# A change to a kernel

A Trainium2 kernel in raw Bass. Each change is traced through the code before it is run; then its result is given, and at the end why.

## The inputs

From the reference program:

~~~python
D_MODEL = 1024
BATCH = 1
SEQ = 2048
DEPTH = 1
CHUNK = 64
Q_BLOCK = 128
MLA_HEADS = 8
MLA_NOPE = 64
MLA_ROPE = 32
MLA_V = 64
MLA_Q_RANK = 256
MLA_KV_RANK = 128
ROPE_THETA = 10000.0
D_MLA = MLA_HEADS * MLA_V
HG_HEADS = 4
HG_DK = 128
HG_DV = 128
D_HG = HG_HEADS * HG_DV
D_MIX = D_MLA + D_HG
IN_SIZES = (MLA_Q_RANK, MLA_KV_RANK, MLA_ROPE, HG_HEADS * HG_DK, HG_HEADS * HG_DV, HG_HEADS * HG_DK, HG_HEADS * HG_DV)
IN_COLS = sum(IN_SIZES)
N_GROUPS = 4
EXPERTS_PER_GROUP = 8
N_EXPERTS = N_GROUPS * EXPERTS_PER_GROUP
TOP_K = 2
D_EXPERT = 512
MOE_BLOCK = 128
RMS_EPS = 1e-6
LN_EPS = 1e-5
ALPHA = (2.0 * DEPTH) ** 0.25
BETA = (8.0 * DEPTH) ** -0.25
kernel_name = "hybrid_mla_hgrn2_hiermoe_deepnorm"
~~~

The reference program's inputs, by name, type and shape:

~~~text
x: float32 [1, 2048, 1024]
positions: int32 [1, 2048]
w_in: float32 [1, 1024, 2464]
q_norm_g: float32 [1, 256]
w_uq: float32 [1, 256, 768]
kv_norm_g: float32 [1, 128]
w_ukv: float32 [1, 128, 1024]
mla_out_g: float32 [1, 512]
hg_lb_logits: float32 [2, 512]
hg_norm_g: float32 [1, 128]
w_out: float32 [1, 1024, 1024]
ln1_g: float32 [1, 1024]
ln1_b: float32 [1, 1024]
w_router_group: float32 [1, 1024, 4]
b_router_group: float32 [1, 4]
w_router_expert: float32 [1, 1024, 32]
b_router_expert: float32 [1, 32]
w1: float32 [1, 32, 1024, 512]
w3: float32 [1, 32, 1024, 512]
w2: float32 [1, 32, 512, 1024]
ln2_g: float32 [1, 1024]
ln2_b: float32 [1, 1024]
~~~

## The kernel

This version passes the check below. Parts that the changes do not touch are left out, as marked.

~~~python
from contextlib import ExitStack
import numpy as np
import concourse.bass as bass
from concourse import mybir
F32 = mybir.dt.float32
I32 = mybir.dt.int32
U32 = mybir.dt.uint32
F32R = mybir.dt.float32r
ALU = mybir.AluOpType
ACT = mybir.ActivationFunctionType
AX = mybir.AxisListType.X
P = 128
SEQ, DM = 2048, 1024
KT = DM // P
# ... lines 15 to 18 left out
NG, EPG = 4, 8
NE = NG * EPG
DE = 512
NT = SEQ // P
# ... lines 23 to 47 left out
LATE = 4
EARLY = (NT - LATE) // 2
CHOOSE, PLACE = 21, 16
# ... lines 51 to 56 left out
        self.op, self.cell, self.sem = op, cell, sem
# ... lines 58 to 64 left out
def since(eng, sem, count):
    if not isinstance(count, int) or count > 0:
        eng.wait_ge(sem, count)
# ... lines 68 to 121 left out
def phase_a(nc, t, d):
    with ExitStack() as ctx:
        sb = lambda name, shape, dt=F32: ctx.enter_context(nc.sbuf_tensor(name, shape, dt))
        sems = []
        def sem(name):
            sems.append(nc.alloc_semaphore(name))
            return sems[-1]
        psum = lambda name: ctx.enter_context(nc.psum_tensor(name, [P, 512], F32))
# ... lines 130 to 159 left out
        PAIR = ((B[0], B[1]), (U[0], U[1]))
# ... lines 161 to 187 left out
        with nc.Block() as block:
# ... lines 189 to 384 left out
            def _(act):
# ... lines 386 to 417 left out
                def span(m, last):
# ... lines 419 to 452 left out
                    for i in range(2):
                        act.wait_ge(k_turned, m * 2 + 1 + i)
                        nc.scalar.copy(kt[:, i], heads(U[2 + i])).then_inc(kt_ready, 1)
# ... lines 456 to 464 left out
                def raws(j):
                    first, second = PAIR[j % 2]
# ... lines 467 to 470 left out
                    for n in range(2):
                        b = first[:, n * SPAN:(n + 1) * SPAN]
                        nc.scalar.copy(raw(j, n), b).then_inc(c_raw, 1)
                        nc.scalar.square(csq[:, j % 2, n, :], b).then_inc(c_sq, 1)
                    act.wait_ge(c_done, 2 * j + 2)
                    nc.scalar.copy(raw(j, 2), second[:, 0:SPAN]).then_inc(c_raw, 1)
                    nc.scalar.square(csq[:, j % 2, 2, :], second[:, 0:SPAN]).then_inc(c_sq, 1)
                    nc.scalar.copy(t["krp"][:, j * SPAN:(j + 1) * SPAN], second[:, SPAN:2 * SPAN]).then_inc(kr_ready, 1)
# ... lines 479 to 500 left out
            def _(v):
                def x_part(l):
                    for n in range(2):
                        at = slice(n * (KT // 2), (n + 1) * (KT // 2))
                        v.wait_ge(xh_ready, l * 2 + 1 + n)
                        v.tensor_tensor(xl[0][:, at], xt[:, at], xh[0][:, at].bitcast(F32), ALU.subtract).then_inc(xl_ready, 1)
                def split_half(part, w, k, n):
                    v.wait_ge(w_hi, part * 2 + 1 + k // (KT // 2))
                    lo = wl[w][:, k:k + KT // 2, 0:n]
                    v.tensor_tensor(lo, lo.bitcast(F32), wh[w][:, k:k + KT // 2, 0:n].bitcast(F32), ALU.subtract).then_inc(w_lo, 1)
# ... lines 511 to 513 left out
                def split_c():
                    for k in range(0, KT, KT // 2):
# ... lines 516 to 519 left out
                        v.tensor_tensor(wh["f"][:, at, W_F:W_KR + P], wl["f"][:, at, shared].bitcast(F32), wh["f"][:, at, shared].bitcast(F32),
                                        ALU.subtract).then_inc(w_lo, 1)
                bounds = [0]
                def step(ins):
                    bounds[0] += 1
                    ins.then_inc(bound, 1)
                    v.wait_ge(bound, bounds[0])
# ... lines 527 to 545 left out
                def span(m, last):
# ... lines 547 to 575 left out
                    v.tensor_tensor(lmx[:, :, 1:NC + 1], b4[:, :, :, C - 1], b4[:, :, :, C // 2 - 1], ALU.subtract).then_inc(carry, 1)
# ... lines 577 to 584 left out
                    v.tensor_tensor(bc, bc, mid, ALU.subtract).then_inc(centred, 1)
# ... lines 586 to 718 left out
def phase_b(nc, t, d):
    with ExitStack() as ctx:
        sb = lambda name, shape, dt=F32: ctx.enter_context(nc.sbuf_tensor(name, shape, dt))
        t["spent"] = []
        def sem(name):
            t["spent"].append(nc.alloc_semaphore(name))
            return t["spent"][-1]
        psum = lambda name, n=512: ctx.enter_context(nc.psum_tensor(name, [P, n], F32))
# ... lines 727 to 749 left out
        exp_done = sem("exp_done"); turned = sem("turned"); t_hi = sem("t_hi"); t_lo = sem("t_lo"); weighed = sem("weighed")
# ... lines 751 to 765 left out
        with nc.Block() as block:
# ... lines 767 to 791 left out
            def _(pe):
# ... lines 793 to 850 left out
                def turn(u):
# ... lines 852 to 859 left out
                    ins.then_inc(turned, 1)
# ... lines 861 to 879 left out
                def fold(n):
                    pe.wait_ge(o_copied, n + 1)
                    for i in range(2):
                        ins = pe.matmul(O[n % 2][:, 2 * P + i * VD:2 * P + (i + 1) * VD], oT[:, n % 2, i * P:(i + 1) * P], t["stack"][:],
                                        start=True, stop=True)
                    ins.then_inc(o_folded, 1)
# ... lines 886 to 902 left out
            def _(act):
                for c in range(4):
                    act.wait_ge(folded, c + 1)
                    for x in range(2):
                        half = slice(64 - 64 * x, 128 - 64 * x)
                        nc.scalar.copy(kh[half, x, c * 512:(c + 1) * 512], S[c][half, :]).then_inc(rope_copied, 1)
                def copy(p):
                    kind, h, c = p
                    m, at = PREP_NO[p], slice(c * 512, (c + 1) * 512)
                    b = S[S_AT["prep", p] % 4]
                    act.wait_ge(prep, m + 1)
                    if kind == "q":
                        half, no = slice(h % 2 * 64, h % 2 * 64 + 64), chunk_no(p)
                        if no >= 2:
                            act.wait_ge(q_lo, no - 1)
                        nc.scalar.copy(qst[half, no % 2], b[half, :]).then_inc(q_copied, 1)
                    elif kind == "k":
                        for x in range(2):
                            half = slice(x * 64, x * 64 + 64)
                            nc.scalar.copy(kh[half, key_slot(h + x), at], b[half, :]).then_inc(k_copied, 1)
                    else:
                        for x in range(2):
                            nc.scalar.copy(vs[:, (h + x) % 3, 4 * c:4 * c + 4, 0:VD],
                                           b[:].rearrange("p (i x c) -> p x i c", i=4, x=2)[:, x]).then_inc(v_hi, 1)
                def round_q(p):
# ... lines 928 to 930 left out
                    nc.scalar.copy(qh[:, no % QRING], qst[:, no % 2]).then_inc(q_hi, 1)
                def exp(n, i, j):
                    w, tile = width(n, i, j), 2 * n + i
                    if j == 0:
                        act.wait_ge(nmx_ready, tile + 1)
                        if n >= 2:
                            act.wait_ge(turned, UNIT_AT[n - 1])
# ... lines 938 to 941 left out
                def cast(u):
                    act.wait_ge(turned, u + 1)
# ... lines 944 to 946 left out
                    nc.scalar.copy(ph[:, u % RING, 0:w], T[u % NTB][:, 0:w]).then_inc(t_hi, 1)
                def copy_o(n):
# ... lines 949 to 951 left out
                    nc.scalar.copy(oT[:, n % 2], O[n % 2][:, 0:2 * P]).then_inc(o_copied, 1)
# ... lines 953 to 977 left out
            def _(pool):
                for no in range(NQC):
                    pool.wait_ge(q_hi, no + 1)
                    nc.gpsimd.tensor_tensor(ql[:, no % QRING], qst[:, no % 2], qh[:, no % QRING].bitcast(F32), ALU.subtract).then_inc(q_lo, 1)
# ... lines 982 to 987 left out
            def _(v):
# ... lines 989 to 991 left out
                def rope_rest(c):
                    for x in range(2):
                        half, at = slice(64 - 64 * x, 128 - 64 * x), slice(c * 512, (c + 1) * 512)
                        v.wait_ge(rope_copied, 2 * c + 1 + x)
                        v.tensor_tensor(kl[half, x, at], S[c][half, :], kh[half, x, at].bitcast(F32), ALU.subtract).then_inc(rope_lo, 1)
# ... lines 997 to 1014 left out
                def split_k(p):
                    kind, h, c = p
                    at, b = slice(c * 512, (c + 1) * 512), S[S_AT["prep", p] % 4]
                    for x in range(2):
                        half = slice(x * 64, x * 64 + 64)
                        v.wait_ge(k_copied, K_AT[PREP_NO[p]] + 1 + x)
                        v.tensor_tensor(kl[half, key_slot(h + x), at], b[half, :], kh[half, key_slot(h + x), at].bitcast(F32),
                                        ALU.subtract).then_inc(k_lo, 1)
                def split_v(p):
# ... lines 1024 to 1026 left out
                    for x in range(2):
                        rows = vs[:, (h + x) % 3, 4 * c:4 * c + 4]
                        v.tensor_tensor(rows[:, :, VD:2 * VD], b[:].rearrange("p (i x c) -> p x i c", i=4, x=2)[:, x],
                                        rows[:, :, 0:VD].bitcast(F32), ALU.subtract).then_inc(v_lo, 1)
# ... lines 1031 to 1050 left out
                def rest(u):
                    w = len(pair_halves(*UNITS[u])) * P
                    v.wait_ge(t_hi, u + 1)
                    v.tensor_tensor(pl[:, u % RING, 0:w], T[u % NTB][:, 0:w], ph[:, u % RING, 0:w].bitcast(F32),
                                    ALU.subtract).then_inc(t_lo, 1)
# ... lines 1056 to 1061 left out
                def divide(n):
# ... lines 1063 to 1067 left out
                    v.tensor_tensor(a[:, n % 4], O[n % 2][:, 2 * P:2 * P + 2 * VD].rearrange("p (i c) -> p i c", i=2),
                                    rin[:, both].unsqueeze(2).broadcast_to([P, 2, VD]), ALU.mult).then_inc(a_ready, 1)
# ... lines 1070 to 1085 left out
def choose(v, go, t, s, pair, w):
    logits = t["lg"][:, pair, :]
# ... lines 1088 to 1108 left out
def ranked(v, go, t, s, ranks, w):
    for i in range(w):
        go(v.tensor_tensor(s["rk"][:, i], ranks[:, 0, i], t["carry"][:], ALU.add))
        go(v.tensor_tensor(t["carry"][:], ranks[:, 1, i], t["carry"][:], ALU.add))
def spots(v, go, t, s, pair, w):
    four = lambda a: a.unsqueeze(3).broadcast_to([P, 2, w, P])
    go(v.tensor_tensor(s["pr"][:], t["oh"][:, :, pair, :], s["rk"][:].unsqueeze(1).broadcast_to([P, 2, w, NE]), ALU.mult))
# ... lines 1116 to 1122 left out
    go(v.tensor_copy(t["q"][:, :, pair], s["qq"][:]))
    go(v.tensor_tensor(t["at_row"][:, :, pair, :], t["rows"][:, R_BLOCK:R_BLOCK + P].unsqueeze(1).unsqueeze(1).broadcast_to([P, 2, w, P]),
                       four(s["sl"][:]), ALU.is_equal))
    go(v.tensor_tensor(t["at_tok"][:, :, pair, :], t["at_row"][:, :, pair, :].bitcast(F32),
                       t["token"][:, pair].unsqueeze(1).unsqueeze(3).broadcast_to([P, 2, w, P]), ALU.mult))
def route_scratch(sb, w):
    return {n: sb(f"r{w}_{n}", [P] + shape) for n, shape in (
        ("gmax", [w]), ("geq", [w, NG]), ("ix", [w]), ("eq", [w, NE]), ("e1", [w, NE]), ("e2", [w, NE]), ("m1", [w]), ("m2", [w]), ("both", [w, NE]),
        ("rk", [w, NE]), ("pr", [2, w, NE]), ("sl", [2, w]), ("qq", [2, w]), ("ranks", [2, w, NE]))}
class Chain:
    def __init__(self, eng, sem, base):
        self.eng, self.sem, self.base, self.n = eng, sem, base, 0
# ... lines 1135 to 1138 left out
def phase_c(nc, t, d):
    with ExitStack() as ctx:
        sb = lambda name, shape, dt=F32: ctx.enter_context(nc.sbuf_tensor(name, shape, dt))
        sem = lambda name: ctx.enter_context(nc.semaphore(name))
        psum = lambda name, n=512: ctx.enter_context(nc.psum_tensor(name, [P, n], F32))
        wr, rb, ga = (t[n] for n in ("wr", "rb", "ga"))
        g1 = sb("g1", [P, DM]); b1 = sb("b1", [P, DM])
        c_loaded = sem("c_loaded")
# ... lines 1147 to 1153 left out
        an = sb("an", [P, 2, 512])
        ah = sb("anT_hi", [P, 2, 4, P], F32R); al = sb("anT_lo", [P, 2, 4, P], F32R)
        hp = sb("hp", [P, 2, DM])
        st = sb("st", [P, 2, 2, 6])
# ... lines 1158 to 1164 stand in the diff
        L = psum("cL")
        r_loaded = sem("r_loaded"); x_loaded = sem("xc_loaded")
# ... lines 1167 to 1173 stand in the diff
        hd = d["h"].rearrange("(s i p) n -> s i p n", p=P, i=2)
        STEPS = NT // 2
        held = sem("hold_c")
        rs = route_scratch(sb, 2)
        r_consts = sem("route_consts"); routed = sem("route_steps"); cleared = sem("carry_cleared"); counted = sem("pair_counted")
        GROUP = CHOOSE + PLACE
        pair_at = lambda p: slice(2 * p, 2 * p + 2) if isinstance(p, int) else bass.ds(2 * p, 2)
# ... lines 1181 to 1184 left out
        def rows_of(m):
            return t["rts_first"] if isinstance(m, int) and m == 0 else rts
        def words(n):
            if n < 4:
                return t["wo_raw"][:, n]
            return hp[:, n - 4] if n < 6 else hT[:, n - 6].rearrange("p k n -> p (k n)")
        def steps(eng, step):
            step(0, True, False)
            step(1, False, False)
            with eng.Fori(2, STEPS - 1) as m:
                step(m, False, False)
            step(STEPS - 1, False, True)
        with nc.Block() as block:
            @block.sync
            def _(sp):
# ... lines 1200 to 1205 left out
                for name, src in (("wr", d["w_router"].rearrange("(k p) n -> p k n", p=P)), ("rb", d["b_router"].broadcast_to([P, NG + NE]))):
                    sp.dma_start(t[name][:], src).then_inc(c_loaded, 16)
                sp.dma_start(xs[:], xd[0]).then_inc(x_loaded, 16)
                sp.dma_start(g1[:], d["ln1_g"].broadcast_to([P, DM])).then_inc(g_loaded, 16)
                sp.dma_start(b1[:], d["ln1_b"].broadcast_to([P, DM])).then_inc(g_loaded, 16)
                for name in ("rows", "before", "token"):
                    sp.dma_start(t[name][:], d[name]).then_inc(r_consts, 16)
                def step(m, last):
                    if not last and (not isinstance(m, int) or m > 0):
                        sp.wait_ge(rl_ready, m * 2 + 2)
                        sp.dma_start(rts[:], rT[:, :, bass.ds((m + 1) * 2 * P, 2 * P)]).then_inc(r_loaded, 16)
                    if not last:
                        sp.wait_ge(a_norm, m * 2 + 2)
                        sp.dma_start(ap[:], ad[m + 1]).then_inc(a_loaded, 16)
                    for i in range(2):
                        if i == 1 and not last:
                            sp.wait_ge(res, m * 4 + 4)
                            sp.dma_start(xs[:], xd[m + 1]).then_inc(x_loaded, 16)
                        sp.wait_ge(h_ready, m * 2 + 1 + i)
                        sp.dma_start(hd[m, i], hp[:, i]).then_inc(stored[i], 16)
                        sp.dma_start(zd[m, i], hp[:, i]).then_inc(stored[i], 16)
                step(0, False)
                with sp.Fori(1, STEPS - 1) as m:
                    step(m, False)
                step(STEPS - 1, True)
                for i in range(2):
                    sp.wait_ge(stored[i], 32 * STEPS)
            @block.tensor
            def _(pe):
                def share(m, i, part):
                    if part == 1 and (not isinstance(m, int) or m > 0):
                        pe.wait_ge(res, m * 4 + 2 * i - 2)
                    opening = i == 0 and part == 1 and isinstance(m, int) and m == 0
                    if i == 0 and part == 0 and isinstance(m, int) and m == 0:
# ... lines 1240 to 1243 left out
                    for half in range(2):
                        at = slice(half * 512, (half + 1) * 512)
# ... lines 1246 to 1259 left out
                def turn_a(m, i):
                    pe.wait_ge(a_norm, m * 2 + i + 1)
                    if i > 0 or not isinstance(m, int) or m > 0:
                        pe.wait_ge(ah_ready, m * 2 + i)
                        pe.wait_ge(al_ready, m * 2 + i)
                    for k in range(4):
                        ins = pe.transpose(A[0][:, k * P:(k + 1) * P], an[:, i, k * P:(k + 1) * P], t["ident"][:])
# ... lines 1267 to 1285 stand in the diff
                    pe.matmul(L[:, 64:64 + 2 * NE], t["before"][:], both, start=True, stop=True)
                    pe.matmul(L[:, 64 + 2 * NE:64 + 4 * NE], t["ones"][:], both, start=True, stop=True).then_inc(counted, 1)
                def begin():
                    share(0, 0, 1)
                    share(0, 1, 1)
                    turn_a(0, 0)
                    turn_a(0, 1)
# ... lines 1293 to 1319 stand in the diff
                    if isinstance(m, int) and m == 0:
                        act.wait_ge(t["rts_first_loaded"], 16)
                    else:
# ... lines 1323 to 1332 stand in the diff
                            act.wait_ge(a_sum, m * 2 + i)
                        act.wait_ge(a_loaded, m * 16 + 16)
                        nc.scalar.activation(an[:, i, :], ap[:, i, :], ACT.Square,
                                             accum_out=ass[:, i:i + 1]).then_inc(a_sum, 1)
                    act.wait_ge(a_sum, m * 2 + 2)
                    if not first:
                        act.wait_ge(a_rs, m)
                    nc.scalar.activation(ars[:], ass[:], ACT.Sqrt, scale=1.0 / 512, bias=t["cols"][:, C_REPS:C_REPS + 1]).then_inc(a_root, 1)
                def norm_a(m, first):
                    act.wait_ge(a_rs, m + 1)
                    for i in range(2):
                        if not first:
                            act.wait_ge(a_turned, m * 2)
                        nc.scalar.activation(an[:, i, :], ap[:, i, :], ACT.Copy, scale=ars[:, i:i + 1]).then_inc(a_norm, 1)
                def step(m, first, last):
                    for i in range(2):
                        act.wait_ge(a_turned, m * 2 + 1 + i)
                        if not first:
                            act.wait_ge(mixed, m * 2 + i - 1)
                        nc.scalar.copy(ah[:, i], A[0][:].rearrange("p (k n) -> p k n", k=4)).then_inc(ah_ready, 1)
                    if not last:
                        measure_a(m + 1, False)
                    for i in range(2):
                        act.wait_ge(aggr, m * 2 + 1 + i)
                        if not first:
# ... lines 1358 to 1369 stand in the diff
                        split_r(0, 1)
                        measure_a(0, True)
                        norm_a(0, True)
                        act.wait_ge(ga_loaded, 16)
                    act.wait_ge(w_loaded[n], 16)
                    if k < 4:
                        nc.scalar.activation(wh[:, k], words(n), ACT.Copy, scale=ga[:, k:k + 1]).then_inc(wh_ready, 1)
# ... lines 1377 to 1383 stand in the diff
                with pool.Fori(0, STEPS) as m:
                    for i in range(2):
                        pool.wait_ge(h_steps, m * 4 + 2 * i + 2)
                        nc.gpsimd.tensor_tensor(hp[:, i], hp[:, i], b1[:], ALU.add).then_inc(h_ready, 1)
            @block.vector
# ... lines 1389 to 1400 stand in the diff
                def split_a(m, i):
                    v.wait_ge(ah_ready, m * 2 + i + 1)
                    v.tensor_tensor(al[:, i], A[0][:].rearrange("p (k n) -> p k n", k=4), ah[:, i].bitcast(F32),
                                    ALU.subtract).then_inc(al_ready, 1)
                def invert(m):
                    v.wait_ge(a_root, m + 1)
                    v.reciprocal(ars[:], ars[:]).then_inc(a_rs, 1)
                def step(m, first, last):
                    split_a(m, 0)
# ... lines 1410 to 1415 stand in the diff
                        v.wait_ge(mixed, m * 2 + 1 + i)
                        v.wait_ge(x_loaded, m * 16 + 16)
                        if not first:
                            v.wait_ge(stored[i], m * 32)
                            v.wait_ge(h_turned, m * 4 + 2 * i - 2)
                        for half in range(2):
                            sl = slice(half * 512, (half + 1) * 512)
# ... lines 1423 to 1434 left out
                        v.tensor_scalar(hp[:, i], hp[:, i], mv[:, i, 0:1], rstd[:, i:i + 1], ALU.subtract, ALU.mult).then_inc(h_steps, 1)
                        v.wait_ge(h_steps, m * 4 + 2 * i + 1)
                        if first and i == 0:
                            v.wait_ge(g_loaded, 32)
                        v.tensor_tensor(hp[:, i], hp[:, i], g1[:], ALU.mult).then_inc(h_steps, 1)
                        if i == 0 and not first:
# ... lines 1441 to 1447 stand in the diff
                                spots(v, go, t, rs, pair_at(m - 2), 2)
# ... lines 1449 to 1459 stand in the diff
                        split_r(0, 1)
                        invert(0)
                        v.wait_ge(ga_loaded, 16)
                    v.wait_ge(wh_ready, n + 1)
                    if k < 4:
                        v.scalar_tensor_tensor(wl[:, k], words(n), ga[:, k:k + 1], wh[:, k].bitcast(F32),
                                               ALU.mult, ALU.subtract).then_inc(wl_ready, 1)
                    else:
# ... lines 1468 to 1482 stand in the diff
        sem = lambda name: ctx.enter_context(nc.semaphore(name))
        rows = t["rows"]
        s = route_scratch(sb, LATE)
        gexp, ee = sb("d_exps", [P, NT, NG]), sb("ee", [P, NT])
        pgrp = sb("pgrp", [P, NT]); den = sb("den", [P, NT]); scaled = sb("d_gates", [P, 2, NT])
        nblk = sb("nblk", [P, NE]); over = sb("d_over", [P, 2, NT]); bend = sb("bend", [P, NE]); bbeg = sb("bbeg", [P, NE])
        where = sb("where", [P, 2, NT, NE]); bb = sb("bb", [P, 2, NT])
        at_blk = sb("at_blk", [P, 2, NT, NBP], F32R); at_gate = sb("at_gate", [P, 2, NT, 2, NBP], F32R)
        scaled_hi = sb("d_gates_hi", [P, 2, NT], F32R); scaled_lo = sb("d_gates_lo", [P, 2, NT])
        past = sb("past", [P, NE]); full = sb("full", [P, 1]); tails = sb("tails", [P, NRP])
        order = sb("order", [P, NRP + 3]); packed = sb("packed", [P, NRP])
        pad = sb("d_pad", [P, NBP]); away = sb("d_away", [P, NBP])
        rk = ctx.enter_context(nc.psum_tensor("dW", [P, 2, LATE, NE], F32))
        tk = ctx.enter_context(nc.psum_tensor("dT", [P, 512], F32))
        sh = ctx.enter_context(nc.psum_tensor("dS", [P, 512], F32))
        xr = ctx.enter_context(nc.psum_tensor("dX", [P, 512], F32))
        listed = sem("d_listed"); copied = sem("residual_copied"); steps = sem("dve_d_steps"); exps = sem("d_exps_done"); ranks = sem("d_ranks")
        tokens = sem("d_tokens"); gates = sem("d_shares")
        idx_ready, gathered = t["idx_ready"], t["gathered"]
        late = slice(NT - LATE, NT)
        at = {}
        nc.clear_and_free_semaphores(t["spent"])
        with nc.Block() as block:
            @block.vector
            def _(v):
                go = Chain(v, steps, 0)
                def step(ins, name=None):
                    go(ins)
                    if name:
                        at[name] = go.n
                rest = slice(NBP, 2 * NRP)
# ... lines 1514 to 1517 left out
                v.wait_ge(ranks, 1)
# ... lines 1519 to 1522 left out
                step(v.tensor_tensor_scan(bend[:], t["ones"][:, 0:NE], nblk[:], 0.0, ALU.mult, ALU.add))
                step(v.tensor_tensor(bbeg[:], bend[:], nblk[:], ALU.subtract))
                spots(v, go, t, s, late, LATE)
                every = lambda a: a.unsqueeze(1).unsqueeze(1).broadcast_to([P, 2, NT, NE])
# ... lines 1527 to 1586 left out
            def _(pe):
# ... lines 1588 to 1590 left out
                pe.matmul(rk[:, 1].rearrange("p n e -> p (n e)"), t["ones"][:], b, start=True, stop=True).then_inc(ranks, 1)
# ... lines 1592 to 1605 left out
            def _(pool):
                pool.wait_ge(idx_ready, 1)
                Hold("add", t["cell"], t["hold_e"])(nc.gpsimd, 0)
                nc.gpsimd.indirect_dma_start(out=t["xg"][:, 0], out_offset=None, in_=d["h"],
                                             in_offset=bass.IndirectOffsetOnAxis(ap=t["idx"][:, 0:1], axis=0)).then_inc(gathered, 16)
            @block.sync
            def _(sp):
                for name, k in (("w1", KT), ("w3", KT), ("w2", DE // P)):
                    src = d[name][0]
                    with sp.Fori(0, 1) as zero:
                        sp.dma_start(t[name + "_raw"][:, bass.ds(zero + k, k)].bitcast(F32), src).then_inc(t[name + "_loaded"], 16)
                sp.dma_start(d["z"][SEQ:SEQ + P], d["h"][0:P]).then_inc(copied, 16)
                sp.wait_ge(copied, 16)
def phase_e(nc, t, d):
    with ExitStack() as ctx:
        sb = lambda name, shape, dt=F32: ctx.enter_context(nc.sbuf_tensor(name, shape, dt))
        sem = lambda name: ctx.enter_context(nc.semaphore(name))
        psum = lambda name, n=512: ctx.enter_context(nc.psum_tensor(name, [P, n], F32))
# ... lines 1624 to 1678 left out
        def cell(eng, name, r):
# ... lines 1680 to 1703 left out
        with nc.Block() as block:
            @block.sync
            def _(sp):
                def load(w, e, side):
                    sp.dma_start(w.words(side).bitcast(F32), w.src[bass.ds(e, 1)].rearrange("o p k n -> p (o k) n")).then_inc(w.loaded[side], 16)
# ... lines 1709 to 1721 left out
                for name, src in (("g2", "ln2_g"), ("b2", "ln2_b")):
                    sp.dma_start(t[name][:], d[src].broadcast_to([P, DM])).then_inc(t["ln2_loaded"], 16)
# ... lines 1724 to 1733 left out
            def _(pool):
                hold = Hold("add", t["cell"], held)
                def hold_tail(before):
                    pool.wait_ge(t_held, before)
                    nc.gpsimd.tensor_tensor(t["cell"][:, 5:6], t["cell"][:, 4:5], t["cell"][:, 4:5], ALU.add).then_inc(t_held, 1)
                def gather(r, side, before):
# ... lines 1740 to 1745 left out
                    nc.gpsimd.indirect_dma_start(out=xg[:, side], out_offset=None, in_=d["h"],
                                                 in_offset=bass.IndirectOffsetOnAxis(ap=idx[:, 2 * side:2 * side + 1], axis=0)).then_inc(gathered, 16)
                def gather_tail(r, side, lo, scattered):
# ... lines 1749 to 1751 left out
                    nc.gpsimd.indirect_dma_start(out=xgt[:], out_offset=None, in_=d["h"],
                                                 in_offset=bass.IndirectOffsetOnAxis(ap=idx[0:TAIL, 2 * side + 1:2 * side + 2], axis=0)).then_inc(t_gathered, 16)
# ... lines 1754 to 1778 left out
                nc.gpsimd.indirect_dma_start(out=yt, out_offset=None, in_=d["h"],
                                             in_offset=bass.IndirectOffsetOnAxis(ap=idx[0:TAIL, 1:2], axis=0)).then_inc(t_stored, 16)
# ... lines 1781 to 1793 left out
            def _(pe):
# ... lines 1795 to 1818 left out
                def first(r, tails):
# ... lines 1820 to 1871 left out
                def second_tail(r, lo, turned, hi=w2.hi):
                    low = rest(w2, r)
                    pe.wait_ge(xl_ready, turned)
# ... lines 1875 to 1889 left out
                def turn_up_tail(lo, turned):
                    pe.wait_ge(t_sum, summed(lo, "up"))
                    pe.wait_ge(xs_lo, turned + 1)
# ... lines 1893 to 1917 left out
            def _(act):
                def x_part(r):
                    for n in range(2):
                        act.wait_ge(x_turned, r * 2 + 1 + n)
                        nc.scalar.copy(xh[:, 4 * n:4 * n + 4, :], four(X[n][:])).then_inc(xh_ready, 1)
                def split_hi(w, r, side, free, count):
# ... lines 1924 to 1926 left out
                    for half in range(2):
                        at = slice(half * (w.k // 2), (half + 1) * (w.k // 2))
                        nc.scalar.copy(w.hi[:, at], w.words(side)[:, at].bitcast(F32)).then_inc(w.hi_ready if half else w.hi_half, 1)
                def split_first(r, side, half):
# ... lines 1931 to 1935 left out
                    nc.scalar.copy(w1.hi[:, at], w1.words(side)[:, at].bitcast(F32)).then_inc(w1.hi_ready if half else w1.hi_half, 1)
                def x_tail(lo):
                    act.wait_ge(t_turned, lo + 2)
                    act.wait_ge(t_h, lo * len(H_DONE) + 1)
                    nc.scalar.copy(xs[:, :, 0:TAIL], eight(Z[:])).then_inc(xs_hi, 1)
# ... lines 1941 to 1946 left out
                def y_tail(lo):
# ... lines 1948 to 1950 left out
                    nc.scalar.copy(yt[:, 512:], X[1][TAIL:P, :]).then_inc(t_y_low, 1)
                def u_part(r):
# ... lines 1953 to 1955 left out
                    nc.scalar.copy(uh, four(U[:])).then_inc(uh_ready, 1)
                def u_tail(lo):
                    act.wait_ge(t_up_turned, lo + 2)
                    act.wait_ge(t_y, lo + 1)
                    nc.scalar.copy(us[:, :, 0:TAIL], four(Z[:, 0:K2 * TAIL])).then_inc(us_hi, 1)
                def h_tail(lo):
                    act.wait_ge(t_h, h_done(lo, "h1"))
                    act.wait_ge(t_up_turned, lo + 1)
                    nc.scalar.copy(upt[:], H1[TAIL:P, :]).then_inc(t_low, 1)
# ... lines 1965 to 1967 left out
                    nc.scalar.copy(gpt[:], H3[TAIL:P, :]).then_inc(t_low, 1)
# ... lines 1969 to 1990 left out
                def close(side):
# ... lines 1992 to 1994 left out
                    for half in range(2):
                        at = slice(half * (K2 // 2), (half + 1) * (K2 // 2))
                        nc.scalar.copy(last_hi[:, at], w2.words(side)[:, at].bitcast(F32)).then_inc(w2.hi_ready if half else w2.hi_half, 1)
# ... lines 1998 to 2005 left out
            def _(v):
# ... lines 2007 to 2009 left out
                def x_part(r):
                    for n in range(2):
                        v.wait_ge(xh_ready, r * 2 + 1 + n)
                        v.tensor_tensor(xl[:, 4 * n:4 * n + 4, :], four(X[n][:]), xh[:, 4 * n:4 * n + 4, :].bitcast(F32),
                                        ALU.subtract).then_inc(xl_ready, 1)
                def split_lo(w, r, side):
                    for half in range(2):
                        at = slice(half * (w.k // 2), (half + 1) * (w.k // 2))
                        v.wait_ge(w.hi_ready if half else w.hi_half, r + 1)
                        v.tensor_tensor(w.words(side)[:, at], w.words(side)[:, at].bitcast(F32), w.hi[:, at].bitcast(F32),
                                        ALU.subtract).then_inc(w.lo_ready if half else w.lo_half, 1)
                def x_tail(lo):
                    v.wait_ge(xs_hi, lo + 2)
                    v.tensor_tensor(xs[:, :, TAIL:P], eight(Z[:]), xs[:, :, 0:TAIL].bitcast(F32), ALU.subtract).then_inc(xs_lo, 1)
                def y_part(r, lo):
# ... lines 2025 to 2028 left out
                    v.tensor_scalar(sidx[:], t["home"][:].rearrange("p (a n) -> p a n", a=2)[:, :, bass.ds(r, 1)], 0.0, None, ALU.add).then_inc(home_ready, 1)
# ... lines 2030 to 2037 left out
                def u_part(r):
                    v.wait_ge(uh_ready, r + 1)
                    v.tensor_tensor(ul, four(U[:]), uh.bitcast(F32), ALU.subtract).then_inc(ul_ready, 1)
                def u_tail(lo):
                    v.wait_ge(us_hi, lo + 2)
                    v.tensor_tensor(us[:, :, TAIL:P], four(Z[:, 0:K2 * TAIL]), us[:, :, 0:TAIL].bitcast(F32), ALU.subtract).then_inc(us_lo, 1)
                def gate(r):
# ... lines 2045 to 2047 left out
                    v.tensor_scalar(gcol[:], t["share"][:, bass.ds(r, 1)], 1.0, None, ALU.mult).then_inc(gate_ready, 1)
                def h_tail(r, lo):
                    v.wait_ge(t_sum, lo * len(SUM) + 1)
                    v.tensor_scalar(gcolt[:], t["share"][0:TAIL, bass.ds(NRP + r, 1)], 1.0, None, ALU.mult).then_inc(t_sum, 1)
# ... lines 2052 to 2086 left out
                def close(side):
                    for half in range(2):
                        at = slice(half * (K2 // 2), (half + 1) * (K2 // 2))
                        v.wait_ge(w2.hi_ready if half else w2.hi_half, last + 1)
                        v.tensor_tensor(w2.words(side)[:, at], w2.words(side)[:, at].bitcast(F32), last_hi[:, at].bitcast(F32),
                                        ALU.subtract).then_inc(w2.lo_ready if half else w2.lo_half, 1)
# ... lines 2093 to 2100 left out
def phase_f(nc, t, d):
    with ExitStack() as ctx:
        sb = lambda name, shape, dt=F32: ctx.enter_context(nc.sbuf_tensor(name, shape, dt))
        sem = lambda name: ctx.enter_context(nc.semaphore(name))
# ... lines 2105 to 2116 left out
        with nc.Block() as block:
# ... lines 2118 to 2132 left out
            def _(act):
# ... lines 2134 to 2150 left out
                nc.scalar.copy(gp[:], g2[:]).then_inc(gain_ready, 1)
# ... lines 2152 to 2166 left out
            def _(v):
                hold = Hold("memset", t["cell"], held_v)
                def moment(i):
                    mean, less = mv[:, i, 0:1], mv[:, i, 1:2]
                    v.wait_ge(sums, i + 1)
                    v.scalar_tensor_tensor(less, mean, mean, s2[:, i:i + 1], ALU.mult, ALU.subtract).then_inc(spread, 1)
# ... lines 2173 to 2207 left out
def build(nc, d):
    with ExitStack() as ctx:
# ... lines 2210 to 2218 left out
        t["w_in_loaded"] = [ctx.enter_context(nc.semaphore(f"w_in_loaded{i}")) for i in range(len(W_PARTS) + 2)]
        t["x_loaded"] = ctx.enter_context(nc.semaphore("x_loaded"))
        t["rts_first_loaded"] = ctx.enter_context(nc.semaphore("rts_first_loaded"))
# ... lines 2222 to 2302 left out
~~~

## The check

Each version is built for the chip and then run in the instruction-level simulator with its race detector on. The run must end, and the outputs must be finite and agree with the reference within bounds. A version can fail by a data race, a semaphore race, a deadlock, NaN or inf, wrong values, a read of memory that it has not written, or a refusal by the build. The simulator fills memory that was never written with NaN and refuses most reads of bytes that still belong to an earlier tile. The race detector takes semaphore waits and drains, with what follows from them, as order. Queue order serves between TensorE's matmuls and transposes, except in the row-tile case below; on another engine it does not order a compute instruction's write after an earlier compute instruction's read, whatever the distance. It also counts as data races, when nothing orders them, two engines on one PSUM bank and 32-partition quadrant, reads included; two matmuls from different row tiles of one tiling mode into one bank and quadrant; and two Pool instructions in which different Q7 cores both read or both write the same 16 partitions, the cores being counted from each operand's start partition. A wait on an engine's compute instruction covers its earlier compute instructions. Most reads of SBUF or PSUM bytes last written under another tensor's name are refused, padding included.

## Change 1, to the kernel above

~~~diff
--- before.py
+++ after.py
@@ -1158,7 +1158,10 @@
         mv = sb("mv", [P, 2, 2])
         sd = sb("sd", [P, 2])
         rstd = sb("rstd", [P, 2])
-        hT = sb("hT", [P, 2, KT, P])
+        with ExitStack() as staging:
+            hT = staging.enter_context(nc.sbuf_tensor("hT", [P, 2, KT, P], F32))
+        hTh = sb("hT_hi", [P, KT, 2, P], F32R); hTl = sb("hT_lo", [P, KT, 2, P], F32R)
+        ws = sb("wr_split", [P, KT, P], F32R); lgT = sb("lg_turned", [P, 2 * P])
         A = [psum(f"cA{i}") for i in range(1)]
         M = [psum(f"cM{i}") for i in range(4)]
         H = [psum(f"cH{i}") for i in range(2)]
@@ -1167,7 +1170,8 @@
         a_loaded = sem("a_loaded"); g_loaded = sem("ln1_loaded"); a_sum = sem("a_sum"); a_root = sem("a_root"); a_rs = sem("a_rs"); a_norm = sem("a_norm"); a_turned = sem("a_turned"); ah_ready = sem("ah_ready"); al_ready = sem("al_ready"); rh_ready = sem("rh_ready"); rl_ready = sem("rl_ready"); wh_ready = sem("wh_ready"); wl_ready = sem("wl_ready")
         mixed = sem("mixed"); res = sem("res"); stats = sem("stats"); aggr = sem("aggr"); root = sem("root"); rstd_ready = sem("rstd_ready")
         normed = sem("normed"); h_steps = sem("h_steps"); h_ready = sem("h_ready"); stored = [sem("h_stored0"), sem("h_stored1")]
-        h_turned = sem("h_turned"); hT_dve = sem("hT_dve"); hT_act = sem("hT_act"); l_done = sem("l_done"); l_ready = sem("l_ready")
+        h_turned = sem("h_turned"); hT_lo = sem("hT_lo_ready"); hT_hi = sem("hT_hi_ready"); l_done = sem("l_done"); l_ready = sem("l_ready")
+        l_out = sem("l_out"); l_folded = sem("l_folded"); ws_cleared = sem("ws_cleared"); ws_hi = sem("ws_hi_ready"); ws_lo = sem("ws_lo_ready")
         rT = d["rT"].rearrange("(h p) n -> p h n", p=P)
         xd = d["x"][0].rearrange("(s i p) n -> s p i n", p=P, i=2)
         ad = d["a"].rearrange("(s i p) n -> s p i n", p=P, i=2)
@@ -1267,19 +1271,27 @@
                     ins.then_inc(a_turned, 1)
                 def route(n, i):
                     pe.wait_ge(h_ready, n + 1)
-                    pe.wait_ge(hT_dve, n)
-                    pe.wait_ge(hT_act, n)
+                    since(pe, hT_lo, n * 2)
                     for half in range(2):
                         for k in range(4):
                             ins = pe.transpose(H[half][:, k * P:(k + 1) * P], hp[:, i, (4 * half + k) * P:(4 * half + k + 1) * P], t["ident"][:])
                         ins.then_inc(h_turned, 1)
-                def logits(n, i):
-                    pe.wait_ge(hT_dve, n + 1)
-                    pe.wait_ge(hT_act, n + 1)
-                    pe.wait_ge(l_ready, n + 1)
+                def logits(p):
+                    pe.wait_ge(hT_lo, p * 4 + 4)
+                    if not isinstance(p, int) or p > 0:
+                        pe.wait_ge(l_ready, p)
+                        pe.wait_ge(routed, ((p - 1) if not isinstance(p, int) or p <= EARLY else EARLY - 1) * GROUP + CHOOSE)
                     for k in range(KT):
-                        ins = pe.matmul(L[:, 0:NG + NE], hT[:, i, k, :], wr[:, k, :], start=(k == 0), stop=(k == KT - 1))
+                        pair = lambda x: x[:, k].rearrange("p i n -> p (i n)")
+                        pe.matmul(L[:, 0:2 * P], ws[:, k, :], pair(hTh), start=(k == 0), stop=False)
+                        ins = pe.matmul(L[:, 0:2 * P], ws[:, k, :], pair(hTl), start=False, stop=(k == KT - 1))
                     ins.then_inc(l_done, 1)
+                def fold(p):
+                    pe.wait_ge(l_out, p + 1)
+                    for i in range(2):
+                        ins = pe.matmul(L[:, 256 + i * (NG + NE):256 + (i + 1) * (NG + NE)], lgT[:, i * P:(i + 1) * P],
+                                        t["stack"][:, 0:NG + NE], start=True, stop=True)
+                    ins.then_inc(l_folded, 1)
                 def ranks(p):
                     pe.wait_ge(routed, p * GROUP + CHOOSE - 1)
                     both = rs["both"][:].rearrange("p n e -> p (n e)")
@@ -1293,27 +1305,28 @@
                     share(0, 0, 0)
                     share(0, 1, 0)
                     route(0, 0)
-                def step(m, first):
+                def step(m):
                     turn_a(m, 0)
+                    if not isinstance(m, int) or m > 1:
+                        fold(m - 2)
                     project(m, 0)
-                    if not first:
-                        logits(m * 2 - 2, 0)
-                        route(m * 2 - 1, 1)
-                        if not isinstance(m, int) or m > 1:
-                            ranks(m - 2)
+                    route(m * 2 - 1, 1)
+                    if not isinstance(m, int) or m > 1:
+                        ranks(m - 2)
                     project(m, 1)
-                    if not first:
-                        logits(m * 2 - 1, 1)
+                    if isinstance(m, int):
+                        pe.wait_ge(ws_lo, 1)
+                    logits(m - 1)
                     route(m * 2, 0)
                 begin()
-                pe.wait_ge(c_loaded, 2 * 16)
-                step(1, False)
+                step(1)
                 pe.wait_ge(r_consts, 3 * 16)
                 with pe.Fori(2, STEPS) as m:
-                    step(m, False)
-                logits(NT - 2, 0)
+                    step(m)
+                fold(STEPS - 2)
                 route(NT - 1, 1)
-                logits(NT - 1, 1)
+                logits(STEPS - 1)
+                fold(STEPS - 1)
             @block.scalar
             def _(act):
                 def split_r(m, i):
@@ -1323,10 +1336,16 @@
                         act.wait_ge(r_loaded, m * 16)
                         act.wait_ge(mixed, m * 2 + i - 1)
                     nc.scalar.copy(rh[:, i], rows_of(m)[:, :, i * P:(i + 1) * P]).then_inc(rh_ready, 1)
-                def turned(n, i):
-                    act.wait_ge(h_turned, 2 * n + 2)
-                    act.wait_ge(l_done, n)
-                    nc.scalar.copy(hT[:, i, 4:8, :], H[1][:].rearrange("p (k n) -> p k n", k=4)).then_inc(hT_act, 1)
+                def turned(n, i, pairs):
+                    if pairs is not None:
+                        act.wait_ge(l_done, pairs)
+                    for half in range(2):
+                        act.wait_ge(h_turned, 2 * n + 1 + half)
+                        nc.scalar.copy(hTh[:, 4 * half:4 * half + 4, i, :], H[half][:].rearrange("p (k n) -> p k n", k=4)).then_inc(hT_hi, 1)
+                def out(p):
+                    act.wait_ge(l_done, p + 1)
+                    since(act, l_folded, p)
+                    nc.scalar.copy(lgT[:], L[:, 0:2 * P]).then_inc(l_out, 1)
                 def measure_a(m, first):
                     for i in range(2):
                         if not first or i > 0:
@@ -1358,12 +1377,19 @@
                             act.wait_ge(rstd_ready, m * 2)
                         nc.scalar.activation(sd[:, i:i + 1], mv[:, i, 1:2], ACT.Sqrt, bias=t["cols"][:, C_LEPS:C_LEPS + 1]).then_inc(root, 1)
                         if i == 0 and not first:
-                            turned(m * 2 - 1, 1)
+                            turned(m * 2 - 1, 1, None)
                         if not last:
                             split_r(m + 1, i)
                             if i == 0:
                                 norm_a(m + 1, False)
-                    turned(m * 2, 0)
+                    if first:
+                        act.wait_ge(c_loaded, 2 * 16)
+                        act.wait_ge(ws_cleared, 1)
+                        nc.scalar.copy(ws[:, :, 0:NG + NE], wr[:]).then_inc(ws_hi, 1)
+                        turned(m * 2, 0, None)
+                    else:
+                        out(m - 1)
+                        turned(m * 2, 0, m)
                 split_r(0, 0)
                 for n, k in enumerate(W_ORDER):
                     if n == 4:
@@ -1377,7 +1403,8 @@
                     else:
                         nc.scalar.copy(wh[:, k], words(n)).then_inc(wh_ready, 1)
                 steps(act, step)
-                turned(NT - 1, 1)
+                turned(NT - 1, 1, None)
+                out(STEPS - 1)
             @block.gpsimd
             def _(pool):
                 pool.wait_ge(g_loaded, 32)
@@ -1389,12 +1416,15 @@
             def _(v):
                 hold = Hold("memset", t["cell"], held)
                 def turned(n, i):
-                    v.wait_ge(h_turned, 2 * n + 1)
-                    v.wait_ge(l_done, n)
-                    v.tensor_copy(hT[:, i, 0:4, :], H[0][:].rearrange("p (k n) -> p k n", k=4)).then_inc(hT_dve, 1)
-                def logged(n):
-                    v.wait_ge(l_done, n + 1)
-                    v.tensor_tensor(t["lg"][:, bass.ds(n, 1), :], L[:, 0:NG + NE].unsqueeze(1), rb[:].unsqueeze(1), ALU.add).then_inc(l_ready, 1)
+                    for half in range(2):
+                        at = slice(4 * half, 4 * half + 4)
+                        v.wait_ge(hT_hi, 2 * n + 1 + half)
+                        v.tensor_tensor(hTl[:, at, i, :], H[half][:].rearrange("p (k n) -> p k n", k=4), hTh[:, at, i, :].bitcast(F32),
+                                        ALU.subtract).then_inc(hT_lo, 1)
+                def logged(p):
+                    v.wait_ge(l_folded, p + 1)
+                    v.tensor_tensor(t["lg"][:, pair_at(p), :], L[:, 256:256 + 2 * (NG + NE)].rearrange("p (i n) -> p i n", i=2),
+                                    rb[:].unsqueeze(1).broadcast_to([P, 2, NG + NE]), ALU.add).then_inc(l_ready, 1)
                 def split_r(m, i):
                     v.wait_ge(rh_ready, m * 2 + i + 1)
                     v.tensor_tensor(rl[:, i], rows_of(m)[:, :, i * P:(i + 1) * P], rh[:, i].bitcast(F32), ALU.subtract).then_inc(rl_ready, 1)
@@ -1410,6 +1440,9 @@
                     split_a(m, 1)
                     go = None
                     if not isinstance(m, int) or m > 1:
+                        logged(m - 2)
+                        v.wait_ge(l_ready, m - 1)
+                        v.memset(t["cell"][:, 1:2], 0.0)
                         go = Chain(v, routed, (m - 2) * GROUP)
                         choose(v, go, t, rs, pair_at(m - 2), 2)
                     for i in range(2):
@@ -1441,7 +1474,6 @@
                             if go is not None:
                                 v.wait_ge(counted, m - 1)
                                 go(v.tensor_copy(rs["ranks"][:], L[:, 64:64 + 4 * NE].rearrange("p (a n e) -> p a n e", a=2, n=2)))
-                            logged(m * 2 - 2)
                             turned(m * 2 - 1, 1)
                             if go is not None:
                                 ranked(v, go, t, rs, rs["ranks"], 2)
@@ -1449,11 +1481,12 @@
                                 assert go.n == GROUP
                         if not last:
                             split_r(m + 1, i)
-                    if not first:
-                        logged(m * 2 - 1)
+                    if first:
+                        v.wait_ge(ws_hi, 1)
+                        v.tensor_tensor(ws[:, :, 64:64 + NG + NE], wr[:], ws[:, :, 0:NG + NE].bitcast(F32), ALU.subtract).then_inc(ws_lo, 1)
                     turned(m * 2, 0)
                 v.memset(t["carry"][:], 0.0).then_inc(cleared, 1)
-                v.memset(t["cell"][:, 1:2], 0.0).then_inc(l_ready, 1)
+                v.memset(ws[:].bitcast(F32), 0.0).then_inc(ws_cleared, 1)
                 split_r(0, 0)
                 for n, k in enumerate(W_ORDER):
                     if n == 4:
@@ -1468,15 +1501,14 @@
                         v.tensor_tensor(wl[:, k], words(n), wh[:, k].bitcast(F32), ALU.subtract).then_inc(wl_ready, 1)
                 v.wait_ge(cleared, 1)
                 step(0, True, False)
-                v.wait_ge(c_loaded, 2 * 16)
                 step(1, False, False)
                 v.wait_ge(r_consts, 3 * 16)
                 with v.Fori(2, STEPS - 1) as m:
                     step(m, False, False)
                 step(STEPS - 1, False, True)
-                logged(NT - 2)
+                logged(STEPS - 2)
                 turned(NT - 1, 1)
-                logged(NT - 1)
+                logged(STEPS - 1)
 def phase_d(nc, t, d):
     with ExitStack() as ctx:
         sb = lambda name, shape, dt=F32: ctx.enter_context(nc.sbuf_tensor(name, shape, dt))
~~~

### Trace

1. Hunks in order.
 - Buffers: `hT` moves into a `staging` stack that closes at once. New are `hTh`, `hTl` (8 KiB per partition each), `ws` (4 KiB) and `lgT` (1 KiB).
 - Semaphores: `hT_dve`/`hT_act` give way to `hT_lo`/`hT_hi`. Added are `l_out`, `l_folded`, `ws_cleared`, `ws_hi`, `ws_lo`.
 - TensorE: `route` waits on `hT_lo`; `logits(p)` covers a tile pair in L[:, 0:256]; `fold` writes L[:, 256:328]; `step` is reordered and the `c_loaded` wait goes.
 - ScalarE: `turned` copies both H banks; `out` copies L to `lgT`; step 0 writes `ws[:, :, 0:36]`.
 - VectorE: `turned` subtracts on both H banks; `logged(p)` handles a pair; the cell memset moves into the step; `ws` is cleared and its low part written at 64:100.

2. `hT` is still used by `words(n)` for n = 6, 7 after its stack closes. If the allocator reuses the place, `hTh` has the same 8 KiB. Can ScalarE overwrite weights still being read?
 - The first `hTh` write, in `turned(0, 0, None)`, waits `h_turned` 1. That comes from `route(0,0)`, which waits `h_ready` 1; Pool gives it after VectorE's `h_steps` in step 0.
 - VectorE reaches step 0 after every weight subtraction, each behind `wh_ready, n + 1`. ScalarE's own reads and the weight loads (`w_loaded`) therefore lie in the same chain.
 - By name, `hT` is read only before, and both halves of `hTh` are written before `logits(0)` reads them, by `hT_lo` 4. The order holds. Whether the builder minds a handle used after its scope is not printed.

3. `ws`: VectorE clears all of it and increments `ws_cleared`. ScalarE waits that and `c_loaded` 32, then writes 0:36 and increments `ws_hi`. VectorE waits `ws_hi` and writes 64:100.
 - Does the removed `c_loaded` wait expose `wr` or `rb`? VectorE's read of `wr`, and later of `rb` in `logged`, follows `ws_hi`, which follows `c_loaded`. TensorE waits `ws_lo` at the integer step m=1, before `logits(0)`. No byte of `ws` is unwritten.

4. H banks, tile n. `route(n)` gives `h_turned` 2n+1, 2n+2. ScalarE reads H[half] after 2n+1+half; VectorE reads the same bank after `hT_hi` 2n+1+half.
 - Can two engines share a bank? ScalarE on H[1] may run beside VectorE on H[0], which are different banks. `route(n+1)` waits `hT_lo` 2n+2, after both VectorE reads, themselves after both ScalarE copies. The Trainium skill's PSUM page counts read against read as a collision too; the waits exclude it here.

5. Reuse of `hTh` and `hTl`. `turned(2m, 0, m)` waits `l_done` m, so logits of pairs 0..m-1 are over.
 - At m=1: `l_done` 1. At m=7: `l_done` 7. The odd tile, `turned(2m+1, 1, None)`, runs a step later on ScalarE, behind that same wait. At the end `turned(15, 1, None)` follows `turned(14, 0, 7)`.
 - VectorE's `hTl` writes follow `hT_hi`, hence the same wait. `logits(p)` waits `hT_lo` 4p+4: 4 at p=0, 32 at p=7, four increments per pair.

6. L holds logits at 0:256, ranks at 64:192 and folded logits at 256:328. Does the overlap destroy ranks or logits?
 - Step m on TensorE: `fold(m-2)`, `ranks(m-2)`, `logits(m-1)`. `fold(m-2)` waits `l_out` m-1, so ScalarE has read pair m-2 before ranks overwrite it.
 - `logits(m-1)` waits `routed` at (m-2)*37+21. `ranks` waits for 20 of that group; the ranks copy on VectorE is chained step 22, just before `turned(2m-1, 1)`. `logits(m-1)` also waits `hT_lo` 4m, which that `turned` raises, so the copy has read L.
 - Ends: p=6 gives 5*37+21; p=7 exceeds EARLY=6 and also gives 5*37+21, the last group made in this phase (m=7). No wait exceeds what is produced.

7. Bank order on L across engines. `logged(p)` reads after `l_folded` p+1. The next TensorE write is `ranks(p)`, behind choose steps that follow `logged`; for p=6 it is `logits(7)`, behind `l_ready` 7, reached after logged 0..6.
 - `out(p)` reads after `l_done` p+1, when `logged(p-1)` (through `l_ready` p) and the ranks copy are past. `fold(p)` waits `l_out` p+1. ScalarE and VectorE are never both on L.
 - Accumulation bits: a start clears the bank's bits, per the Trainium skill's PSUM page, but the sixteen logits matmuls run with none between, and folds and ranks are single matmuls. No group is left open.

8. `lgT`: `out(p)` waits `l_folded` p before rewriting it; p=0 skips through `since`. `fold` reads after `l_out`. Both matmuls use 128 rows, so one row tile.

9. Values. `ws` puts high weights on output rows 0:36 and low on 64:100. Multiplying by `hTh` and `hTl` gives all four products.
 - Folding through `stack[:, 0:36]` must add row j and row 64+j. The attention `fold` applies the same matrix to a stacked high and low half of VD=64 columns, which fits. Its declaration and dtype are left out.
 - `lg` slots: pairs 0..5 in steps 2..7, then 12:14 and 14:16. Shapes are [P, 2, 36] throughout.

10. Could the new order lock?
 - m=2: `fold(0)` needs `out(0)` from ScalarE step 1, which needs `logits(0)` of TensorE step 1. VectorE `logged(0)` needs only that fold; `ranks(0)` needs choose; VectorE's `turned(3,1)` follows its counted wait, while ScalarE's `turned(3,1)` needs `aggr` from before that point.
 - `logits(1)` needs `hT_lo` 8, `l_ready` 1 and the copy: all earlier in VectorE step 2. `out(1)` needs `l_folded` 1, present. VectorE's closing `turned(4,0)` waits ScalarE after `out(1)`; nothing turns back.
 - Tail: fold 6, route 15, logits 7, fold 7 against out 6, turned 15, out 7 and logged 6, turned 15, logged 7. It drains. The body of `project` is left out.

11. The cell memset. VectorE waits `l_ready` m-1, exactly the count after `logged(m-2)`, so choose sees written `lg`. The memset writes column 1 without an increment; the chained choose steps after it increment `routed`, and waits on those cover it before the next trip's memset. The reads of that column, if any, are in the left-out Hold class.

12. Space: a net 13 KiB if `hT` is overlaid; the total cannot be formed. PSUM stays at 1+4+2+1 = 8 banks. VectorE subtractions take one PSUM and one SBUF input, which is allowed.

13. Weighing: no certain fault appears. The riskiest new access is `logits(m-1)` over columns 64:192 of L while ranks await copying; the `hT_lo` wait closes it. Residual risk lies in space, the released handle and the unseen `stack`. The forecast is that the version passes.

Verdict before the run: it passes the check (chance of passing: 80 in 100).

### Result

The version passed the check. It also gave the right result on a Trainium2 chip.

## Why change 1 passed

A near version deadlocked:

~~~text
DeadlockException: Deadlock detected!
simulate(): machine quiescent with 41 timeline(s) still parked — deadlock:
  core 0 I-14620: parked on SemWait { wait: SyncWait { sync_type: semaphore, id: 197, ant_name: Some("route_steps"), wait_mode: sem_ge_imm, wait_value: Some(243), wait_reg: None }, receive_overhead_ns: 29 }
  core 0 I
~~~

From that version to this one:

~~~diff
--- before.py
+++ after.py
@@ -1281,5 +1281,5 @@
                     if not isinstance(p, int) or p > 0:
                         pe.wait_ge(l_ready, p)
-                        pe.wait_ge(routed, (p - 1) * GROUP + CHOOSE)
+                        pe.wait_ge(routed, ((p - 1) if not isinstance(p, int) or p <= EARLY else EARLY - 1) * GROUP + CHOOSE)
                     for k in range(KT):
                         pair = lambda x: x[:, k].rearrange("p i n -> p (i n)")
@@ -1326,5 +1326,4 @@
                 fold(STEPS - 2)
                 route(NT - 1, 1)
-                pe.wait_ge(hT_lo, NT * 2)
                 logits(STEPS - 1)
                 fold(STEPS - 1)
@@ -1444,4 +1443,5 @@
                         logged(m - 2)
                         v.wait_ge(l_ready, m - 1)
+                        v.memset(t["cell"][:, 1:2], 0.0)
                         go = Chain(v, routed, (m - 2) * GROUP)
                         choose(v, go, t, rs, pair_at(m - 2), 2)
~~~

The easiest place to break is TensorE's last `logits(STEPS - 1)`. For p = 1 to 6, `logits(p)` overwrites columns of L that hold the ranks of pair p - 1, so it must wait until VectorE has copied them; the wait on `hT_lo` provides that, since VectorE's `turned(2 * p + 1, 1)` follows the copy. No ranks are written between `logits(6)` and `logits(7)`, so the last call needs no later count.

VectorE makes one group of GROUP = 21 + 16 = 37 increments in each of steps 2 to 7, so groups 0 to 5 exist and `routed` ends at 6 * 37 = 222. In the loop p = m - 1 runs from 1 to 6, and the wait is (p - 1) * 37 + 21, at most 206. At p = 7 the clamp to `EARLY - 1` = 5 keeps it at 206. `l_ready` 7 covers `logged(6)`, VectorE's last read of folded logits before `logits(7)`.

The near version asked for (7 - 1) * 37 + 21 = 243, the value printed with "route_steps". No instruction could raise the count past 222, so TensorE parked and the engines waiting on it stayed parked. The rule is from the code's own counts: a wait must not exceed what is incremented.

Of the other differing lines, the dropped `pe.wait_ge(hT_lo, NT * 2)` asked for 32, the same as `logits(7)`'s own 4 * 7 + 4; the message does not involve the added memset.

The trace in hindsight. The forecast was right. Step 6 decided it: it ran p = 6 and p = 7 against the six groups made and found both waits at 5 * 37 + 21 = 206. One sentence of step 12 is too wide: the new subtraction into `ws[:, :, 64:64 + NG + NE]` takes two SBUF inputs, `wr` and `ws`, not one PSUM and one SBUF input; both start at partition 0, so the verdict is untouched. 

Step 11 rested on the left-out bodies of Chain and Hold, step 9 on the unseen `stack`, step 10 left the body of `project` open, and step 2 guessed at the allocator's reuse of `hT`. The pass settles for this build that the released handle is accepted, the space suffices and the folded values agree; the chip's right result supports the values there too.

To carry over. When a wait in a loop is computed from the trip number and the same helper is called again after the loop, compare its value at that last call with the total that the producing engine really increments.
